# Modulated trunk of retention, gated FFN, pooling and top-2 mixture of experts

A Trainium2 kernel in Tile, and a series of changes to it. Each change is traced through the code, then its result is given.

The kernel runs 256 tokens through a retention layer, a gated FFN, windowed pooling, a top-2 mixture of 8 experts and a final norm. Weights stream by DMA from the sync queue into the buffers of `ring`; ScalarE and VectorE split most of them into float32r parts `hi` and `lo`, and TensorE adds the partial products up in PSUM banks. The expert part walks 56 `BLOCKS` that interleave wide and narrow experts: each trip computes gate and up products, runs the down product of two blocks earlier, and calls `step()` to fit in the gathers and combines of other experts. Tiles share slots by tag, a slot passes on when every access of its tile is done, and semaphores are generated from the recorded accesses. `behind` adds issue-order edges after chosen instructions of the same engine.

## The inputs

The reference program's inputs, by name, type and shape:

~~~text
x: float32 [1, 256, 1024]
c: float32 [1, 1024]
ada_w: float32 [2, 1024, 6144]
ada_b: float32 [2, 6144]
norm_gain: float32 [2, 2, 1024]
ret_w_in: float32 [1, 1024, 6144]
ret_gn_gain: float32 [1, 2048]
ret_w_out: float32 [1, 2048, 1024]
ffn_w_gate: float32 [1, 1024, 2816]
ffn_w_up: float32 [1, 1024, 2816]
ffn_w_down: float32 [1, 2816, 1024]
pool_w: float32 [1, 4, 256, 256]
pool_b: float32 [1, 4, 256]
pool_scale: float32 [1, 1024]
moe_router: float32 [1, 1024, 8]
moe_w_gate: float32 [1, 8, 1024, 3584]
moe_w_up: float32 [1, 8, 1024, 3584]
moe_w_down: float32 [1, 8, 3584, 1024]
final_norm_gain: float32 [1024]
~~~

## The kernel

This version passes the check below.

~~~python
import math
from collections import deque
from contextlib import ExitStack, contextmanager, nullcontext
import concourse.bass as bass
import concourse.tile as tile
from concourse import mybir
from concourse.bass import ds
from concourse._compat import with_exitstack
F = mybir.dt.float32
R = mybir.dt.float32r
I32 = mybir.dt.int32
AF = mybir.ActivationFunctionType
ALU = mybir.AluOpType
AX = mybir.AxisListType
PSUM = bass.MemoryType.PSUM
SP = mybir.EngineType.SP
P = 128
D = 1024
KD = D // P
T = 256
TB = T // P
EPS = 1e-6
NH = 4
DV = 512
DFF = 2816
NFB = DFF // 256
NE = 8
DFE = 3584
NJ = DFE // 512
WINDOWS = (2, 4, 8, 16)
C_GAIN, C_ADAB, C_PB, C_PS, C_FG, C_GN, C_RT = 0, 32, 128, 136, 144, 152, 168
N_COLS = C_RT + 64
K_ID, K_TRI, K_IOTA, K_LOW, K_DM = 0, 128, 256, 384, 448
K_CS = K_DM + NH * 384
K_BAND = K_CS + 2 * TB * P
N_CONST = K_BAND + 4 * 384
W_FIRST = (8, 4, 0, 2)
W_REST = (5, 9, 1, 3, 6, 10, 7, 11)
N_RAW, N_SPL, N_E8, N_OHT = 6, 3, 4, 4
HALF = P // 2
N_WIDE = 3
WIDE = tuple(0 < p <= N_WIDE for p in range(NE))
_wide = iter([(p, j) for p in range(1, N_WIDE + 1) for j in range(NJ)])
_narrow = iter([(p, j) for p in range(N_WIDE + 1, NE) for j in range(NJ)])
BLOCKS = [(0, j) for j in range(NJ)] + [next(_wide if t % 7 in (0, 2, 4) else _narrow) for t in range(7 * NJ)]
assert len(set(BLOCKS)) == NE * NJ and BLOCKS[-1] == (NE - 1, NJ - 1)
ALWAYS = math.inf
SPARE = ((8, "a8", 2, 2), (11, "kd", 1, 3), (12, "qk", 1, 10), (12, "cb", 1, ALWAYS), (9, "T_l", 1, ALWAYS))
ADA_B, ADA_O, ADA_F = (1, 1, 1, 1, 1, 1, 1, 1), (3, 3, 0, 0), (0, 0, 4, 4, 3, 3, 3, 3, 3, 3, 0)
@with_exitstack
def trunk(ctx, tc, x, cols, c_row, const, ada_0, ada, w_0, w_in, w_out, f_gu, f_dn, pool_w, m_g, m_u, m_d, out):
    nc = tc.nc
    cst = ctx.enter_context(tc.tile_pool(name="cst", bufs=1))
    act = ctx.enter_context(tc.tile_pool(name="act", bufs=1))
    sm = ctx.enter_context(tc.tile_pool(name="sm", bufs=3))
    psA = ctx.enter_context(tc.tile_pool(name="psA", bufs=6, space=PSUM))
    psT = ctx.enter_context(tc.tile_pool(name="psT", bufs=2, space=PSUM))
    def bank():
        return psA.tile([P, 512], F, tag="a", name="bank")
    def tbank():
        return psT.tile([P, 512], F, tag="t", name="tbank")
    def buf(tag, shape, bufs=1, dt=F, name=None):
        return act.tile([P] + shape, dt, tag=tag, name=name or tag, bufs=bufs)
    def w2(shape, name, dt=F):
        return buf("w2", shape, 4, dt, name)
    c1 = act.tile([1, D], F, tag="g_row", name="c1", bufs=1)
    nc.sync.dma_start(c1, c_row)
    xs = cst.tile([P, TB, D], F, name="xs")
    for b in range(TB):
        nc.sync.dma_start(xs[:, b], x[b * P:(b + 1) * P, :])
    kp = cst.tile([P, K_DM], F, name="kp")
    ident = kp[:, K_ID:K_ID + P]
    col = cst.tile([P, N_COLS], F, name="col")
    nc.sync.dma_start(ident, const[:, K_ID:K_ID + P])
    ada_first = act.tile([P, 2048], F, tag="raw", name="raw", bufs=N_RAW)
    nc.sync.dma_start(ada_first, ada_0[0])
    nc.sync.dma_start(col, cols)
    one = cst.tile([P, 1], F, name="one")
    nc.vector.memset(one, 1.0)
    ones = one.to_broadcast([P, P])
    fold = cst.tile([P, HALF], F, name="fold")
    nc.vector.tensor_add(fold, ident[:, 0:HALF], ident[:, HALF:P])
    cb = buf("cb", [2048])[:, :D]
    silu_c = nc.scalar.activation(c1, c1, AF.Silu)
    for h in range(2):
        ps = tbank()
        nc.tensor.matmul(ps, one[0:1].to_broadcast([1, P]), c1[:, 512 * h:512 * (h + 1)], start=True, stop=True)
        nc.vector.tensor_copy(cb[:, 512 * h:512 * (h + 1)], ps)
    def split(hi, lo, src):
        return nc.scalar.activation(hi, src, AF.Copy), nc.vector.tensor_sub(lo, src, hi.bitcast(F))
    @contextmanager
    def behind(*instructions):
        with ExitStack() as s:
            for i in instructions:
                s.enter_context(tc.issue_after(i.ins))
            yield
    ring = deque([("raw", N_RAW, ALWAYS)] * N_RAW)
    def load(src, in_halves=False):
        tag, bufs, uses = ring.popleft()
        if uses > 1:
            ring.append((tag, bufs, uses - 1))
        t = buf(tag, [2048], bufs, name="raw")
        n = 1024 if in_halves else 2048
        for c in range(0, 2048, n):
            nc.sync.dma_start(t[:, c:c + n], src[:, c:c + n])
        return t
    def weights(src, step=2048, held=((), (), (), ()), in_halves=False):
        parts, splits = [], []
        for h in range(0, src.shape[1], 2048):
            t = load(src[:, h:h + 2048], in_halves)
            hi = buf("w_hi", [2048], N_SPL, R)
            lo = buf("w_lo", [2048], N_SPL, R)
            for c in range(0, 2048, step):
                strip = slice(c, c + step)
                with behind(*held[len(splits)]):
                    splits.append(split(hi[:, strip], lo[:, strip], t[:, strip]))
            parts.append((hi, lo))
        def at(c, n=512):
            hi, lo = parts[c // 2048]
            return hi[:, c % 2048:c % 2048 + n], lo[:, c % 2048:c % 2048 + n]
        at.splits = splits
        return at
    def mm3(ps, xh, xl, wh, wl, start, stop):
        nc.tensor.matmul(ps, xh, wh, start=start, stop=False)
        nc.tensor.matmul(ps, xh, wl, start=False, stop=False)
        nc.tensor.matmul(ps, xl, wh, start=False, stop=stop)
    mod = cst.tile([P, 96], F, name="mod")
    def ada_sums(src, ms, w=None):
        if w is None:
            w = load(src)
        for s, m in zip((w[:, :D], w[:, D:]), ms):
            nc.vector.scalar_tensor_tensor(s, s, 1.0, cb, op0=ALU.mult, op1=ALU.mult, accum_out=mod[:, m:m + 1])
    ada_done = 0
    def ada_next(n):
        nonlocal ada_done
        for _ in range(n):
            if ada_done < 40:
                m = 16 + 2 * ada_done
                ada_sums(ada[ada_done], (m, m + 1))
                ada_done += 1
                if m % 8 == 6:
                    s = slice(m - 6, m + 2)
                    nc.vector.tensor_add(mod[:, s], mod[:, s], col[:, C_ADAB + m - 6:C_ADAB + m + 2])
    def mcol(l, m):
        return mod[:, 48 * l + 8 * m:48 * l + 8 * m + 8]
    def row_to(ps, cols4):
        for i in range(4):
            nc.tensor.transpose(ps[:, i * P:(i + 1) * P], cols4[:, i:i + 1].to_broadcast([P, P]), ident)
    def row(r, cols8):
        for h in range(0, KD, 4):
            ps = tbank()
            row_to(ps, cols8[:, h:h + 4])
            nc.scalar.activation(r[:, h * P:(h + 4) * P], ps, AF.Copy)
        return r
    def gain_of(l, i):
        c = C_GAIN + (2 * l + i) * KD
        return col[:, c:c + KD]
    def acol(l, s, gain):
        a = cst.tile([P, KD], F, name=f"acol{l}{s}")
        nc.vector.scalar_tensor_tensor(a, mcol(l, s + 1), 1.0, gain, op0=ALU.add, op1=ALU.mult)
        return a
    def rstd_of(ss, scale, n=1):
        v = sm.tile([P, n], F, tag="var", name="var")
        nc.vector.tensor_scalar(v, ss, scale, EPS, op0=ALU.mult, op1=ALU.add)
        s = sm.tile([P, n], F, tag="sd", name="sd")
        root = nc.scalar.activation(s, v, AF.Sqrt)
        r = sm.tile([P, n], F, tag="rstd", name="rstd")
        nc.vector.reciprocal(r, s)
        return r, root
    def norm_scale(b, junk):
        ss = sm.tile([P, 2], F, tag="ss", name="ss")
        for n in range(2):
            c = slice(512 * n, 512 * (n + 1))
            nc.scalar.activation(junk[:, c], xs[:, b, c], AF.Square, accum_out=ss[:, n:n + 1])
        v = sm.tile([P, 1], F, tag="ssum", name="ssum")
        nc.vector.tensor_add(v, ss[:, 0:1], ss[:, 1:2])
        return rstd_of(v, 1.0 / D)
    def table(func, after):
        t = sm.tile([P, 1], F, tag="tab", name="tab")
        nc.scalar.activation(t, after, func, scale=0.0)
    def normed(xn, b):
        rs, root = norm_scale(b, xn[:, b])
        return root, nc.vector.tensor_scalar_mul(xn[:, b], xs[:, b], rs), rs
    def hT_parts():
        return buf("T_h", [KD, T], dt=R), buf("T_l", [KD, T], dt=R)
    def mod_f(vector, out, ps, a, s, k):
        if vector:
            nc.vector.tensor_scalar(out, ps, a[:, k:k + 1], s[:, k:k + 1], op0=ALU.mult, op1=ALU.add)
        else:
            nc.scalar.activation(out, ps, AF.Identity, scale=a[:, k:k + 1], bias=s[:, k:k + 1])
    def mod_T(hi, lo, ps, a, s, k, vector=False):
        t = w2([ps.shape[1]], "hT_f")
        mod_f(vector, t, ps, a, s, k)
        return split(hi, lo, t)
    def transpose4(src):
        ps = tbank()
        for i in range(4):
            nc.tensor.transpose(ps[:, i * P:(i + 1) * P], src[:, i * P:(i + 1) * P], ident)
        return ps
    def tok(b):
        return slice(b * P, (b + 1) * P)
    with behind(silu_c):
        table(AF.Sqrt, one)
    xn = buf("a8", [TB, D], 2, name="xn")
    for b in range(TB):
        normed(xn, b)
    hh, hl = hT_parts()
    a1 = cst.tile([P, KD], F, name="a1")
    xT = buf("e8", [KD, T], N_E8, name="xT")
    for b in range(TB):
        for g in range(0, KD, 4):
            ps = transpose4(xn[:, b, g * P:(g + 4) * P])
            nc.scalar.activation(xT[:, g:g + 4, tok(b)], ps.rearrange("p (c t) -> p c t", c=4), AF.Copy)
    scale1 = cst.tile([P, KD], F, name="scale1")
    nc.vector.tensor_scalar(scale1, col[:, C_ADAB + 8:C_ADAB + 16], 1.0, None, op0=ALU.add)
    first = [[tbank() for _ in range(TB)]] + [[bank() for _ in range(TB)] for _ in range(3)]
    for k in range(KD):
        ada_sums(ada_0[k], (k, 8 + k), None if k else ada_first)
        nc.scalar.activation(mod[:, k:k + 1], mod[:, k:k + 1], AF.Identity, bias=col[:, C_ADAB + k:C_ADAB + k + 1])
        nc.vector.scalar_tensor_tensor(a1[:, k:k + 1], mod[:, 8 + k:9 + k], scale1[:, k:k + 1], gain_of(0, 0)[:, k:k + 1],
                                       op0=ALU.add, op1=ALU.mult)
        h_k = mod_T(hh[:, k], hl[:, k], xT[:, k], a1, mod, k)
        at = weights(w_0[k], 1024, held=((), h_k))
        for f in range(4):
            wh, wl = at(512 * f)
            for b in range(TB):
                mm3(first[f][b], hh[:, k, tok(b)], hl[:, k, tok(b)], wh, wl, k == 0, k == KD - 1)
    kd = buf("kd", [K_BAND - K_DM])
    nc.sync.dma_start(kd, const[:, K_DM:K_BAND])
    nc.sync.dma_start(kp[:, P:K_DM], const[:, P:K_DM])
    def rotary(pss):
        for b in range(TB):
            c0 = K_CS - K_DM + 2 * P * b
            cs = kd[:, c0:c0 + 2 * P].rearrange("p (s o d) -> p s o d", s=2, o=1)
            psv = pss[b].rearrange("p (a d) -> p a d", d=P)
            pc = w2([2, 2, P], "rot_c")
            qs = w2([2, 2, P], "rot_s")
            for d, i in ((pc, 0), (qs, 1)):
                nc.vector.tensor_mul(d.rearrange("p h s d -> p (h s) d"), psv, cs[:, i].to_broadcast([P, 4, P]))
            o = w2([2, 2, P], "rot_o")
            nc.vector.tensor_sub(o[:, :, 0], pc[:, :, 0], qs[:, :, 1])
            nc.vector.tensor_add(o[:, :, 1], qs[:, :, 0], pc[:, :, 1])
            ps = transpose4(o.rearrange("p h s d -> p (h s d)"))
            yield b, ps.rearrange("p (c t) -> p c t", c=4)
    def win_done(f, pss, st):
        if f < 4:
            if f < 2:
                st["qk"] = buf("qk", [2, 4, T])
            d = st["qk"][:, f // 2]
            for b, ps in rotary(pss):
                nc.scalar.activation(d[:, :, tok(b)], ps, AF.Copy)
        else:
            h = f % 4
            if f"vy{h}" not in st:
                st[f"vy{h}"] = buf("a8", [2, TB, DV], 2)
            for b in range(TB):
                if f < 8:
                    nc.scalar.activation(st[f"vy{h}"][:, 0, b], pss[b], AF.Copy)
                else:
                    nc.scalar.activation(st[f"vy{h}"][:, 1, b], pss[b], AF.Silu)
    def scores(h, st):
        ps = tbank()
        i0 = 2 * (h % 2)
        q, k = st["qk"][:, 0], st["qk"][:, 1]
        for i in (i0, i0 + 1):
            nc.tensor.matmul(ps[:, 0:256], k[:, i, 0:P], q[:, i, :], start=(i == i0), stop=(i > i0))
        for i in (i0, i0 + 1):
            nc.tensor.matmul(ps[:, 256:384], k[:, i, P:T], q[:, i, P:T], start=(i == i0), stop=(i > i0))
        s = st[f"s{h}"] = buf("dT", [384], 2, name="sT")
        nc.vector.tensor_mul(s, ps[:, 0:384], kd[:, 384 * h:384 * (h + 1)])
    def attend(h, st):
        s, vy = st[f"s{h}"], st[f"vy{h}"]
        v, y = vy[:, 0], vy[:, 1]
        yT = st[f"yT{h}"] = buf("e8", [2, 4, T], N_E8, R, name="yT")
        os = []
        mv = sm.tile([P, TB, 2], F, tag="mv", name="mv")
        for b in range(TB):
            o = bank()
            nc.tensor.matmul(o, s[:, tok(b)], v[:, 0], start=True, stop=(b == 0))
            if b:
                nc.tensor.matmul(o, s[:, 256:384], v[:, 1], start=False, stop=True)
            bn = sm.tile([P, 6], F, tag="bn", name="bn")
            nc.vector.bn_stats(bn, o)
            nc.vector.bn_aggr(mv[:, b], bn)
            nc.vector.scalar_tensor_tensor(y[:, b], o, mv[:, b, 0:1], y[:, b], op0=ALU.subtract, op1=ALU.mult)
        rs, _ = rstd_of(mv[:, :, 1], 1.0, TB)
        for b in range(TB):
            nc.scalar.activation(y[:, b], y[:, b], AF.Copy, scale=rs[:, b:b + 1])
            ps = transpose4(y[:, b])
            for i in range(4):
                gain = col[:, C_GN + 4 * h + i:C_GN + 4 * h + i + 1]
                p1, hi = ps[:, i * P:(i + 1) * P], yT[:, 0, i, tok(b)]
                nc.scalar.activation(hi, p1, AF.Copy, scale=gain)
                nc.vector.scalar_tensor_tensor(yT[:, 1, i, tok(b)], p1, gain, hi.bitcast(F),
                                               op0=ALU.mult, op1=ALU.subtract)
    def residual(b, h, ps, grow):
        c = slice(512 * h, 512 * (h + 1))
        t = w2([512], "res")
        nc.vector.tensor_mul(t, ps, grow[:, c])
        return nc.vector.tensor_add(xs[:, b, c], xs[:, b, c], t)
    st = {}
    for f, pss in zip(W_FIRST, first):
        win_done(f, pss, st)
    scores(0, st)
    scores(1, st)
    after = {0: [(attend, 0)], 2: [(attend, 1)], 4: [(scores, 2), (scores, 3)], 6: [(attend, 2)], 7: [(attend, 3)]}
    for i, f in enumerate(W_REST):
        at = weights(w_in[i])
        pss = [bank() for _ in range(TB)]
        for k in range(KD):
            wh, wl = at(512 * k)
            for b in range(TB):
                mm3(pss[b], hh[:, k, tok(b)], hl[:, k, tok(b)], wh, wl, k == 0, k == KD - 1)
        win_done(f, pss, st)
        for fn, h in after.get(i, []):
            fn(h, st)
        ada_next(ADA_B[i])
    g_row = row(buf("g_row", [D]), mcol(0, 2))
    acc = [[bank() for _ in range(2)] for _ in range(TB)]
    for h in range(NH):
        yT = st[f"yT{h}"]
        at = weights(w_out[h])
        last = h == NH - 1
        steps = [(i, b) for i in range(4) for b in range(TB)]
        if last:
            steps = [(i, b) for b in range(TB) for i in range(4)]
        for i, b in steps:
            for n in range(2):
                wh, wl = at(1024 * i + 512 * n)
                mm3(acc[b][n], yT[:, 0, i, tok(b)], yT[:, 1, i, tok(b)], wh, wl, h == 0 and i == 0, last and i == 3)
        ada_next(ADA_O[h])
    ring.extend([("e8", N_E8, ALWAYS)] * N_E8)
    xn = buf("a8", [TB, D], 2, name="xn")
    hh, hl = hT_parts()
    a = acol(0, 3, gain_of(0, 1))
    for n in range(2):
        residual(0, n, acc[0][n], g_row)
    for b in range(TB):
        root, scaled, _ = normed(xn, b)
        if b == 0:
            with behind(scaled):
                for n in range(2):
                    added = residual(1, n, acc[1][n], g_row)
            early, late = (root, scaled), (root, added)
        else:
            with behind(root):
                table(AF.Silu, xs[:, b, 0:1])
        for g in range(0, KD, 4):
            ps = transpose4(xn[:, b, g * P:(g + 4) * P])
            for i in range(4):
                k = g + i
                h_done = mod_T(hh[:, k, tok(b)], hl[:, k, tok(b)], ps[:, i * P:(i + 1) * P], a, mcol(0, 3), k, i % 2)
    acc = [[bank() for _ in range(2)] for _ in range(TB)]
    def ffn_T(hd):
        ps = tbank().rearrange("p (c t) -> p c t", c=2)
        for b in range(TB):
            for c in range(2):
                nc.tensor.transpose(ps[:, c, tok(b)], hd[:, b, c * P:(c + 1) * P], ident)
        th = buf("dT", [2, 2, T], 2, R, name="dT")
        split(th[:, 0], th[:, 1], ps)
        return th
    def gu_block(j, hd_before):
        at = weights(f_gu[j], **{} if j else dict(step=1024, held=(early, early, late, late)))
        hd = w2([TB, 256], "ffn_h")
        pss = [bank() for _ in range(TB)]
        th = None
        steps = [(b, k) for b in range(TB) for k in range(KD)] if j == 0 else [(b, k) for k in range(KD) for b in range(TB)]
        for i, (b, k) in enumerate(steps):
            if i == 8 and j:
                th = ffn_T(hd_before)
            wh, wl = at(512 * k)
            mm3(pss[b], hh[:, k, tok(b)], hl[:, k, tok(b)], wh, wl, k == 0, k == KD - 1)
        for b in range(TB):
            sg = w2([256], "sg")
            nc.scalar.activation(sg, pss[b][:, 0:256], AF.Silu)
            nc.vector.tensor_mul(hd[:, b], pss[b][:, 256:512], sg)
        return hd, th
    def down_weights(j):
        return weights(f_dn[:, 2048 * j:2048 * (j + 1)])
    def down_block(j, at, th, c, b):
        for n in range(2):
            wh, wl = at(1024 * c + 512 * n)
            mm3(acc[b][n], th[:, 0, c, tok(b)], th[:, 1, c, tok(b)], wh, wl, j == 0 and c == 0, j == NFB - 1 and c == 1)
    hd = None
    for j in range(NFB):
        hd, th = gu_block(j, hd)
        if 0 < j < NFB - 1:
            at = down_weights(j - 1)
            for c in range(2):
                for b in range(TB):
                    down_block(j - 1, at, th, c, b)
        with behind(*h_done):
            ada_next(ADA_F[j])
        if j == 7:
            g_row = row(buf("g_row", [D]), mcol(0, 5))
            gs = cst.tile([P, KD], F, name="gs")
            nc.vector.tensor_mul(gs, mcol(1, 2), col[:, C_PS:C_PS + KD])
            gsb = cst.tile([P, KD], F, name="gsb")
            nc.vector.tensor_mul(gsb, gs, col[:, C_PB:C_PB + KD])
            r = buf("qk", [2, D], name="pool_rows")
            gs_row, gsb_row = row(r[:, 0], gs), row(r[:, 1], gsb)
            a_p, s_p = acol(1, 0, gain_of(1, 0)), mcol(1, 0)
        if j == 9:
            assert ada_done == 40
            a_m, s_m = acol(1, 3, gain_of(1, 1)), mcol(1, 3)
            rt0 = col[:, C_RT:C_RT + NE * KD].rearrange("p (k e) -> p k e", e=NE)
            rt = cst.tile([P, KD, NE], F, name="rt")
            nc.vector.tensor_mul(rt, rt0, a_m.rearrange("p (k o) -> p k o", o=1).to_broadcast([P, KD, NE]))
            ps = tbank()
            for k in range(KD):
                nc.tensor.matmul(ps[:, 0:NE], s_m[:, k:k + 1].to_broadcast([P, P]), rt0[:, k],
                                 start=(k == 0), stop=(k == KD - 1))
            lg0 = cst.tile([P, NE], F, name="lg0")
            nc.vector.tensor_copy(lg0, ps[:, 0:NE])
    table(AF.Sqrt, hd[:, 1, 0:1])
    last = [(NFB - 2, down_weights(NFB - 2), th)]
    kb = buf("cb", [2048], name="kb")[:, :N_CONST - K_BAND]
    nc.sync.dma_start(kb, const[:, K_BAND:N_CONST])
    wp = load(pool_w)
    for h in range(2):
        w = wp[:, 1024 * h:1024 * (h + 1)].rearrange("p (g i c) -> p g i c", g=2, i=2)
        s = gs_row[:, 512 * h:512 * (h + 1)].rearrange("p (g o c) -> p g o c", g=2, o=1)
        nc.vector.tensor_mul(w, w, s.to_broadcast([P, 2, 2, 256]))
    last.append((NFB - 1, down_weights(NFB - 1), ffn_T(hd)))
    for b in range(TB):
        for j, at, th in last:
            for c in range(2):
                down_block(j, at, th, c, b)
    xn = buf("T_l", [TB, D], name="xn_p")
    hT = buf("a8", [TB, KD, P], 2, name="hT_p")
    hw = buf("kd", [TB, D], name="hw")
    for b in range(TB):
        for n in range(2):
            residual(b, n, acc[b][n], g_row)
        chain_end = normed(xn, b)[0]
        nc.vector.tensor_add(xs[:, b], xs[:, b], gsb_row)
    xT = []
    def turn_xs(b):
        xT.append(buf("dT", [KD, P], 2, name="xT_r"))
        for g in range(0, KD, 4):
            ps = transpose4(xs[:, b, g * P:(g + 4) * P])
            nc.scalar.activation(xT[b][:, g:g + 4], ps.rearrange("p (c t) -> p c t", c=4), AF.Copy)
    def band(ps, n, rows, src, start, stop):
        for i in range(2):
            g = 2 * n + i
            nc.tensor.matmul(ps[:, 256 * i:256 * (i + 1)], kb[:, 384 * g:384 * (g + 1)][:, rows],
                             src[:, 256 * g:256 * (g + 1)], start=(start and i == 0), stop=(stop and i == 1))
    for b in range(TB):
        pooled = [bank() for _ in range(2)]
        for g in range(0, KD, 4):
            ps = transpose4(xn[:, b, g * P:(g + 4) * P])
            for i in range(4):
                mod_f(i % 2, hT[:, b, g + i], ps[:, i * P:(i + 1) * P], a_p, s_p, g + i)
        if b:
            for n in range(2):
                band(pooled[n], n, slice(2 * P, 3 * P), hw[:, 0], True, False)
            turn_xs(0)
        for n in range(2):
            ps = bank()
            for g in (2 * n, 2 * n + 1):
                o, o2 = 256 * (g % 2), 512 * (g % 2)
                for i in range(2):
                    nc.tensor.matmul(ps[:, o:o + 256], hT[:, b, 2 * g + i],
                                     wp[:, 1024 * n + o2 + 256 * i:1024 * n + o2 + 256 * (i + 1)], start=(i == 0), stop=(i == 1))
            nc.scalar.activation(hw[:, b, 512 * n:512 * (n + 1)], ps, AF.Copy)
        for n in range(2):
            band(pooled[n], n, slice(b * P, (b + 1) * P), hw[:, b], b == 0, True)
            c = slice(512 * n, 512 * (n + 1))
            nc.vector.tensor_add(xs[:, b, c], xs[:, b, c], pooled[n])
    lg = cst.tile([P, TB, NE], F, name="lg")
    xn = buf("T_h", [TB, D], name="xn_m")
    turn_xs(1)
    rs = []
    for b in range(TB):
        rs.append(normed(xn, b)[2])
        ps = tbank()
        for k in range(KD):
            nc.tensor.matmul(ps[0:NE, 0:P], rt[:, k], xT[b][:, k], start=(k == 0), stop=(k == KD - 1))
        lT = act.tile([NE, P], F, tag="ohT", name="lT", bufs=N_OHT)
        nc.scalar.activation(lT, ps[0:NE, 0:P], AF.Copy)
        ps = tbank()
        turned = nc.tensor.transpose(ps[:, 0:NE], lT, ident[0:NE, 0:NE])
        nc.vector.scalar_tensor_tensor(lg[:, b], ps[:, 0:NE], rs[b], lg0, op0=ALU.mult, op1=ALU.add)
    def small(shape, name):
        return cst.tile([P] + shape, F, name=name)
    lg_j = lg.rearrange("p b (o e) -> p b o e", o=1).to_broadcast([P, TB, NE, NE])
    lg_e = lg.rearrange("p b (e o) -> p b e o", o=1).to_broadcast([P, TB, NE, NE])
    above = buf("oh", [TB, NE, 2, NE], name="above")
    gt, eq = above[:, :, :, 0], above[:, :, :, 1]
    low = kp[:, K_LOW:K_LOW + 64].rearrange("p (o e j) -> p o e j", o=1, e=NE).to_broadcast([P, TB, NE, NE])
    nc.vector.tensor_tensor(eq, lg_j, lg_e, op=ALU.is_equal)
    nc.vector.tensor_tensor(gt, lg_j, lg_e, op=ALU.is_gt)
    nc.vector.tensor_mul(eq, eq, low)
    sel = small([TB, NE], "sel")
    nc.vector.tensor_reduce(sel, above.rearrange("p b e i j -> p b e (i j)"), axis=AX.X, op=ALU.add)
    nc.vector.tensor_scalar(sel, sel, 2.0, None, op0=ALU.is_lt)
    n_blocks = NE * NJ
    expert = [0] + [None] * (NE - 1)
    def sources():
        def rows(a, i):
            p, j = BLOCKS[i]
            if p == 0:
                return a[j * P:(j + 1) * P, :]
            if expert[p] is None:
                expert[p] = nc.values_load(place_i[0:1, p - 1:p], engines=[SP], min_val=1, max_val=NE - 1,
                                           skip_runtime_bounds_check_because="a permutation of 1 to 7")
            return a[ds((expert[p] * NJ + j) * P, P), :]
        for i in range(n_blocks + 2):
            if i < n_blocks:
                yield rows(m_g, i)
                yield rows(m_u, i)
            if i > 1:
                yield rows(m_d, i - 2)
    srcs = sources()
    once = [ring[i][:2] + (1,) for i in range(2)]
    ring.rotate(-2)
    for place, *spare in SPARE:
        ring.insert(place, tuple(spare))
    ring.extendleft(reversed(once))
    with behind(chain_end):
        coming = weights(next(srcs), 1024)
    ps = tbank()
    wh, _ = coming(0)
    with behind(turned):
        for _ in range(8):
            nc.tensor.matmul(ps, wh[:, 0:P], wh, start=True, stop=True)
    ps = tbank()
    tri = kp[:, K_TRI:K_TRI + P]
    nc.tensor.matmul(ps[:, 0:8], tri, sel[:, 0], start=True, stop=True)
    nc.tensor.matmul(ps[:, 8:16], tri, sel[:, 1], start=True, stop=False)
    nc.tensor.matmul(ps[:, 8:16], ones, sel[:, 0], start=False, stop=True)
    slot = small([TB, NE], "slot")
    nc.vector.tensor_copy(slot, ps[:, 0:16].rearrange("p (b e) -> p b e", b=TB))
    iota = kp[:, K_IOTA:K_IOTA + P]
    def gating():
        mx = small([TB], "mx")
        nc.vector.tensor_reduce(mx, lg, axis=AX.X, op=ALU.max)
        gate = small([TB, NE], "gate")
        bc = lambda a: a.rearrange("p (b o) -> p b o", o=1).to_broadcast([P, TB, NE])
        nc.vector.tensor_sub(gate, lg, bc(mx))
        nc.scalar.activation(gate, gate, AF.Exp)
        nc.vector.tensor_mul(gate, gate, sel)
        den = small([TB], "den")
        nc.vector.tensor_reduce(den, gate, axis=AX.X, op=ALU.add)
        nc.vector.reciprocal(den, den)
        nc.vector.tensor_mul(gate, gate, bc(den))
        return gate, row(buf("g_row", [D], name="g2_row"), mcol(1, 5))
    def ordering():
        N = NE - 1
        ps = tbank()
        for b in range(TB):
            nc.tensor.matmul(ps[:, 0:NE], ones, sel[:, b], start=(b == 0), stop=(b == TB - 1))
        cnt = small([NE], "cnt")
        nc.vector.tensor_copy(cnt, ps[:, 0:NE])
        cj = cnt[:, 1:].rearrange("p (o j) -> p o j", o=1).to_broadcast([P, N, N])
        ce = cnt[:, 1:].rearrange("p (e o) -> p e o", o=1).to_broadcast([P, N, N])
        tmp = buf("oh", [4 * N * N], name="tmp")
        over = tmp[:, 0:2 * N * N].rearrange("p (e i j) -> p e i j", e=N, i=2)
        nc.vector.tensor_tensor(over[:, :, 1], cj, ce, op=ALU.is_equal)
        nc.vector.tensor_tensor(over[:, :, 0], cj, ce, op=ALU.is_gt)
        lower = kp[:, K_LOW:K_LOW + 64].rearrange("p (e j) -> p e j", e=NE)[:, 1:, 1:]
        nc.vector.tensor_mul(over[:, :, 1], over[:, :, 1], lower)
        rank = small([N], "rank")
        nc.vector.tensor_reduce(rank, over.rearrange("p e i j -> p e (i j)"), axis=AX.X, op=ALU.add)
        at = tmp[:, 2 * N * N:3 * N * N].rearrange("p (r e) -> p r e", r=N)
        nc.vector.tensor_tensor(at, rank.rearrange("p (o e) -> p o e", o=1).to_broadcast([P, N, N]),
                                iota[:, 0:N].rearrange("p (r o) -> p r o", o=1).to_broadcast([P, N, N]), op=ALU.is_equal)
        part = tmp[:, 3 * N * N:].rearrange("p (r e) -> p r e", r=N)
        def take(a, out):
            nc.vector.tensor_mul(part, at, a.rearrange("p (o e) -> p o e", o=1).to_broadcast([P, N, N]))
            nc.vector.tensor_reduce(out, part, axis=AX.X, op=ALU.add)
        place = small([N], "place")
        take(iota[:, 1:NE], place)
        place_i = cst.tile([P, N], I32, name="place_i")
        nc.vector.tensor_copy(place_i, place)
        placed = []
        for name, a in (("slot", slot), ("sel", sel), ("gate", gate)):
            t = small([TB, N], name + "_p")
            for b in range(TB):
                take(a[:, b, 1:], t[:, b])
            placed.append(t)
        room = small([NE], "room")
        nc.vector.memset(room[:, 0:1], float(HALF))
        nc.vector.tensor_scalar(room[:, 1:], rank, float(N_WIDE), float(HALF), op0=ALU.is_lt, op1=ALU.mult)
        nc.vector.tensor_scalar(room[:, 1:], room[:, 1:], float(HALF), None, op0=ALU.add)
        more = small([NE], "more")
        nc.vector.tensor_sub(more, cnt, room)
        most = small([1], "most")
        nc.vector.tensor_reduce(most, more, axis=AX.X, op=ALU.max)
        nc.vector.tensor_scalar(most, most, 0.0, None, op0=ALU.max)
        most_i = cst.tile([P, 1], I32, name="most_i")
        nc.vector.tensor_copy(most_i, most)
        return place_i, placed, room, most_i
    def one_hot(slots, sels, narrow):
        oh = buf("oh", [TB, P])
        for b in range(TB):
            if narrow:
                nc.vector.tensor_scalar(oh[:, b].rearrange("p (o s) -> p o s", o=2),
                                        iota[:, 0:HALF].rearrange("p (o s) -> p o s", o=1).to_broadcast([P, 2, HALF]),
                                        slots[b], sels[b], op0=ALU.is_equal, op1=ALU.mult)
            else:
                nc.vector.tensor_scalar(oh[:, b], iota, slots[b], sels[b], op0=ALU.is_equal, op1=ALU.mult)
        return oh
    def prepare(xe, slots, sels, narrow=False, quick=False):
        oh = None
        ohT = buf("ohT", [T], N_OHT, R)
        ns = HALF if narrow else P
        per = 512 // ns
        def gather(n):
            nonlocal oh
            if n == 0:
                oh = one_hot(slots, sels, narrow)
            ps = tbank()
            t = w2([per, ns], "xe_f")
            for i in range(per):
                c = slice(P * (per * n + i), P * (per * n + i + 1))
                for b in range(TB):
                    nc.tensor.matmul(ps[:, i * ns:(i + 1) * ns], xn[:, b, c], oh[:, b, 0:ns], start=(b == 0), stop=(b == TB - 1))
            for i in range(per):
                mod_f(quick and i % 2, t[:, i], ps[:, i * ns:(i + 1) * ns], a_m, s_m, per * n + i)
            if narrow:
                split(xe[:, :, 0], xe[:, :, 1], t)
            else:
                split(xe[:, 0, per * n:per * (n + 1)], xe[:, 1, per * n:per * (n + 1)], t)
        def back():
            ps = tbank()
            for b in range(TB):
                nc.tensor.transpose(ps[:, tok(b)], oh[:, b], ident)
            nc.scalar.activation(ohT, ps[:, 0:T], AF.Copy)
        return xe, ohT, [lambda n=n: gather(n) for n in range(KD // per)] + [back]
    def mm2(ps, x, wh, wl, start, stop):
        nc.tensor.matmul(ps, x, wh, start=start, stop=False)
        nc.tensor.matmul(ps, x, wl, start=False, stop=stop)
    def up(at, xe, narrow=False):
        ps = bank()
        for k in range(KD):
            wh, wl = at(512 * k)
            if narrow:
                mm2(ps, xe[:, k], wh, wl, k == 0, k == KD - 1)
            else:
                mm3(ps, xe[:, 0, k], xe[:, 1, k], wh, wl, k == 0, k == KD - 1)
        return ps
    def hidden(pg, pu):
        sg = w2([512], "sg")
        nc.scalar.activation(sg, pg, AF.Silu)
        hd = w2([512], "moe_h")
        nc.vector.tensor_mul(hd, pu, sg)
        return hd
    def moe_T(hd):
        ps = transpose4(hd)
        th = buf("dT", [2, 4, P], 2, R, name="dT")
        split(th[:, 0], th[:, 1], ps.rearrange("p (c t) -> p c t", c=4))
        return th
    def take_out(ps, name):
        t = w2([512], name)
        nc.scalar.activation(t, ps, AF.Copy)
        return t
    def fold_T(gu):
        ps = tbank().rearrange("p (g c t) -> p g c t", g=2, c=4)
        for i, a in enumerate(gu):
            for c in range(4):
                nc.tensor.matmul(ps[:, i, c], a[:, c * P:(c + 1) * P], fold, start=True, stop=True)
        sg = w2([4, HALF], "sg_n")
        nc.scalar.activation(sg, ps[:, 0], AF.Silu)
        hd = w2([4, HALF], "h_n")
        nc.vector.tensor_mul(hd, ps[:, 1], sg)
        th = buf("dT", [4, 2, HALF], 2, R, name="dT")
        split(th[:, :, 0], th[:, :, 1], hd)
        return th
    def down(at, th, ye, first, last, narrow=False):
        for c in range(4):
            for n in range(2):
                wh, wl = at(1024 * c + 512 * n)
                if narrow:
                    mm2(ye[n], th[:, c], wh, wl, first and c == 0, last and c == 3)
                else:
                    mm3(ye[n], th[:, 0, c], th[:, 1, c], wh, wl, first and c == 0, last and c == 3)
    def combine(ye, ohT, gates, g2_row, last=False):
        yp = buf("kd", [1 if last else 2, D], dt=F if last else R, name="yp")
        def take(n):
            c = slice(512 * n, 512 * (n + 1))
            t = yp[:, 0, c] if last else w2([512], "y_g")
            nc.vector.tensor_mul(t, ye[n], g2_row[:, c])
            if not last:
                split(yp[:, 0, c], yp[:, 1, c], t)
        def give(n, b):
            c = slice(512 * n, 512 * (n + 1))
            ps = tbank()
            if last:
                nc.tensor.matmul(ps, ohT[:, tok(b)].bitcast(F), yp[:, 0, c], start=True, stop=True)
            else:
                nc.tensor.matmul(ps, ohT[:, tok(b)], yp[:, 0, c], start=True, stop=False)
                nc.tensor.matmul(ps, ohT[:, tok(b)], yp[:, 1, c], start=False, stop=True)
            nc.vector.scalar_tensor_tensor(xs[:, b, c], ps, gates[b], xs[:, b, c], op0=ALU.mult, op1=ALU.add)
        return [lambda: (take(0), take(1))] + [lambda n=n, b=b: give(n, b) for n in range(2) for b in range(TB)]
    pick = lambda a, e: [a[:, b, e:e + 1] for b in range(TB)]
    xe_n = buf("a8", [2, KD, 2, HALF], 2, R, name="xe_n")
    xe_of = lambda p: buf("a8", [2, KD, P], 2, R, name="xe") if WIDE[p] else xe_n[:, (p > 0) * (p + 1) % 2]
    ready = {0: prepare(xe_of(0), pick(slot, 0), pick(sel, 0), True, True)}
    for run in ready[0][2]:
        run()
    def behind_next():
        return behind(*coming.splits[len(coming.splits) // 2]) if coming else nullcontext()
    def advance():
        nonlocal coming
        at, src = coming, next(srcs, None)
        coming = None if src is None else weights(src)
        return at
    steps, first_steps = [], []
    def step():
        if first_steps or steps:
            (first_steps or steps).pop(0)()
    def turned_of(i, parts):
        return moe_T(parts) if WIDE[BLOCKS[i][0]] else fold_T(parts)
    def picked(a, placed, p):
        return pick(a, 0) if p == 0 else pick(placed, p - 1)
    outs, ths = {}, {}
    def down_of(i):
        p, j = BLOCKS[i]
        if j == 0:
            outs[p] = [bank(), bank()]
        down(advance(), ths.pop(i), outs[p], j == 0, j == NJ - 1, not WIDE[p])
        if j == NJ - 1 and p < NE - 1:
            while steps:
                steps.pop(0)()
            steps.extend(combine(outs[p], ready[p][1], picked(gate, gate_p, p), g2_row))
            steps.pop(0)()
    def prepare_next(p):
        ready[p] = prepare(xe_of(p), pick(slot_p, p - 1), pick(sel_p, p - 1), not WIDE[p])
        first_steps.extend(ready[p][2])
    mid = None
    for i, (p, j) in enumerate(BLOCKS):
        wide = WIDE[p]
        pg = up(advance(), ready[p][0], not wide)
        with behind_next():
            if not wide:
                g_out = take_out(pg, "g_out")
            if i:
                ths[i - 1] = turned_of(i - 1, mid)
            step()
        pu = up(advance(), ready[p][0], not wide)
        with behind_next():
            mid = hidden(pg, pu) if wide else (g_out, take_out(pu, "u_out"))
            if p == 0 and j == 4:
                prepare_next(1)
            if p == 0 and j == 5:
                prepare_next(N_WIDE + 1)
            if wide and j == NJ - 1 and p < N_WIDE or not wide and j == 4 and N_WIDE < p < NE - 1:
                prepare_next(p + 1)
            step()
        if i > 1:
            down_of(i - 2)
            step()
        if i == 0:
            gate, g2_row = gating()
            place_i, (slot_p, sel_p, gate_p), room, most_i = ordering()
        if i == n_blocks - 8:
            f_row = row(buf("qk", [D], name="f_row"), col[:, C_FG:C_FG + KD])
    ths[n_blocks - 1] = turned_of(n_blocks - 1, mid)
    down_of(n_blocks - 2)
    while steps:
        step()
    last = coming
    down_of(n_blocks - 1)
    steps += combine(outs[NE - 1], ready[NE - 1][1], picked(gate, gate_p, NE - 1), g2_row, True)
    with behind(last.splits[-1][0]):
        table(AF.Sqrt, xs[:, 0, 0:1])
    while steps:
        step()
    def finish():
        for b in range(TB):
            o = buf("a8", [D], 2, name="o")
            rs, _ = norm_scale(b, o)
            for c in (slice(0, 512), slice(512, 1024)):
                nc.vector.scalar_tensor_tensor(o[:, c], xs[:, b, c], rs, f_row[:, c], op0=ALU.mult, op1=ALU.mult)
                nc.sync.dma_start(out[b * P:(b + 1) * P, c], o[:, c])
    finish()
    most = nc.values_load(most_i[0:1, 0:1], min_val=0, max_val=T,
                          skip_runtime_bounds_check_because="a count of 256 tokens at most")
    with tc.If(most > 0):
        slot2 = cst.tile([P, TB, NE], F, name="slot2")
        nc.vector.tensor_sub(slot2, slot, room.rearrange("p (o e) -> p o e", o=1).to_broadcast([P, TB, NE]))
        with tc.For_i(0, NE, 1) as e:
            se = sm.tile([P, TB, 1], F, tag="slot_e", name="slot_e")
            nc.vector.tensor_copy(se, slot2[:, :, ds(e, 1)])
            ge = sm.tile([P, TB, 1], F, tag="gate_e", name="gate_e")
            nc.vector.tensor_copy(ge, gate[:, :, ds(e, 1)])
            sl = sm.tile([P, TB, 1], F, tag="sel_e", name="sel_e")
            nc.vector.tensor_copy(sl, sel[:, :, ds(e, 1)])
            xe, ohT, steps = prepare(buf("a8", [2, KD, P], 2, R, name="xe"), [se[:, b] for b in range(TB)],
                                     [sl[:, b] for b in range(TB)])
            for step in steps:
                step()
            ye = [bank(), bank()]
            for j in range(NJ):
                at = ds((e * NJ + j) * P, P)
                hd = hidden(up(weights(m_g[at, :]), xe), up(weights(m_u[at, :]), xe))
                down(weights(m_d[at, :]), moe_T(hd), ye, j == 0, j == NJ - 1)
            for step in combine(ye, ohT, [ge[:, b] for b in range(TB)], g2_row):
                step()
        finish()
def _constants():
    import numpy as np
    f32 = np.float32
    k = np.zeros((P, N_CONST), f32)
    k[:, K_ID:K_ID + P] = np.eye(P)
    k[:, K_TRI:K_TRI + P] = np.triu(np.ones((P, P)), 1)
    k[:, K_IOTA:K_IOTA + P] = np.arange(P)
    k[:, K_LOW:K_LOW + 64] = np.tril(np.ones((NE, NE)), -1).reshape(1, 64)
    t = np.arange(T)
    for g, w in enumerate(WINDOWS):
        m = ((t[None, :] >= t[:, None]) & (t[None, :] - t[:, None] < w)) / np.minimum(t + 1, w)[None, :].astype(np.float64)
        m = m - np.eye(T)
        o = K_BAND + 384 * g
        k[:, o:o + 128] = m[:P, :P]
        k[:, o + 128:o + 256] = m[P:, P:]
        k[:, o + 256:o + 384] = m[:P, P:]
    for h in range(NH):
        lg = np.log1p(-np.exp2(-5.0 - h))
        d = t[None, :] - t[:, None]
        m = np.where(d >= 0, np.exp(lg * np.maximum(d, 0)), 0.0) * 256 ** -0.5
        o = K_DM + 384 * h
        k[:, o:o + 256] = m[:P, :]
        k[:, o + 256:o + 384] = m[P:, P:]
    half = 128
    inv = f32(10000.0) ** (-np.arange(half, dtype=f32) / f32(half))
    ang = (t.astype(f32)[:, None] * inv[None, :]).astype(np.float64)
    for b in range(TB):
        o = K_CS + 2 * P * b
        k[:, o:o + P] = np.cos(ang[b * P:(b + 1) * P])
        k[:, o + P:o + 2 * P] = np.sin(ang[b * P:(b + 1) * P])
    return k
def _layout(i):
    import numpy as np
    A = {n: np.asarray(a) for n, a in i.items()}
    def cols(a):
        return np.ascontiguousarray(a.reshape(-1, P).T)
    def tiles(w, width):
        kk, n = w.shape[0] // P, w.shape[1] // width
        return w.reshape(kk, P, n, width).transpose(2, 1, 0, 3)
    r = {"x": A["x"].reshape(T, D)}
    router = A["moe_router"][0].reshape(KD, P, NE).transpose(1, 0, 2).reshape(P, KD * NE)
    r["cols"] = np.concatenate([cols(A[n]) for n in ("norm_gain", "ada_b", "pool_b", "pool_scale",
                                                     "final_norm_gain", "ret_gn_gain")] + [router], 1)
    r["c_row"] = A["c"].reshape(1, D)
    r["const"] = _constants()
    w = A["ada_w"].transpose(0, 2, 1).reshape(96, P, D)
    r["ada_0"] = w[:16].reshape(2, KD, P, D).transpose(1, 2, 0, 3).reshape(KD, P, 2048)
    r["ada"] = w[16:].reshape(40, 2, P, D).transpose(0, 2, 1, 3).reshape(40, P, 2048)
    w = A["ret_w_in"][0].reshape(KD, P, 12, 512)
    r["w_0"] = w[:, :, list(W_FIRST)].reshape(KD, P, 2048)
    r["w_in"] = w[:, :, list(W_REST)].transpose(2, 1, 0, 3).reshape(8, P, 4096)
    r["w_out"] = A["ret_w_out"][0].reshape(4, 4, P, D).transpose(0, 2, 1, 3).reshape(4, P, 4096)
    r["f_gu"] = np.concatenate([tiles(A[n][0], 256) for n in ("ffn_w_gate", "ffn_w_up")], 3).reshape(NFB, P, 4096)
    r["f_dn"] = A["ffn_w_down"][0].reshape(22, P, D).transpose(1, 0, 2).reshape(P, 22 * D)
    r["pool_w"] = A["pool_w"][0].reshape(4, 2, P, 256).transpose(2, 0, 1, 3).reshape(P, 2048)
    for n, s in (("m_g", "moe_w_gate"), ("m_u", "moe_w_up")):
        r[n] = A[s][0].reshape(NE, KD, P, NJ, 512).transpose(0, 3, 2, 1, 4).reshape(NE * NJ * P, 4096)
    r["m_d"] = A["moe_w_down"][0].reshape(NE, NJ, 4, P, D).transpose(0, 1, 3, 2, 4).reshape(NE * NJ * P, 4096)
    return {n: np.ascontiguousarray(a) for n, a in r.items()}
def kernel(**inputs):
    import concourse.bacc as _bacc
    from concourse.bass_utils import run_bass_kernel_spmd as _run
    nc = _bacc.Bacc("TRN2", target_bir_lowering=False, num_devices=1, dynamic_dma_scratch_size=1024)
    arrays, args = {}, []
    for name, a in _layout(inputs).items():
        arrays[f"in_{name}_dram"] = a
        args.append(nc.dram_tensor(f"in_{name}_dram", a.shape, mybir.dt.from_np(a.dtype), kind="ExternalInput").ap())
    args.append(nc.dram_tensor("out_0_dram", (T, D), F, kind="ExternalOutput").ap())
    with tile.TileContext(nc) as tc:
        trunk(tc, *args)
    r = _run(nc, [arrays], core_ids=[0])
    return r.results[0]["out_0_dram"].reshape(1, T, D)
~~~

## The check

Each version is built for the chip and then run in the instruction-level simulator with its race detector on. The run must end, and the outputs must be finite and agree with the reference within bounds. A version can fail by a data race (a PSUM bank conflict among them), a semaphore race, a deadlock, NaN or inf, wrong values, a read of memory that it has not written, or a refusal by the build. The simulator fills memory that was never written with NaN and refuses most reads of bytes that still belong to an earlier tile. Tile gives a tile its slot at its first write; tiles of one tag take their slots in the order in which the code first writes them, while other ready work may be reordered; a deadlock over slots is found when the kernel is built.

## Change 1, to the kernel above

~~~diff
--- before.py
+++ after.py
@@ -476,7 +476,7 @@
         ps = tbank()
         for k in range(KD):
             nc.tensor.matmul(ps[0:NE, 0:P], rt[:, k], xT[b][:, k], start=(k == 0), stop=(k == KD - 1))
-        lT = act.tile([NE, P], F, tag="ohT", name="lT", bufs=N_OHT)
+        lT = act.tile([NE, P], F, tag="ohT", name="lT", bufs=2)
         nc.scalar.activation(lT, ps[0:NE, 0:P], AF.Copy)
         ps = tbank()
         turned = nc.tensor.transpose(ps[:, 0:NE], lT, ident[0:NE, 0:NE])
@@ -485,7 +485,7 @@
         return cst.tile([P] + shape, F, name=name)
     lg_j = lg.rearrange("p b (o e) -> p b o e", o=1).to_broadcast([P, TB, NE, NE])
     lg_e = lg.rearrange("p b (e o) -> p b e o", o=1).to_broadcast([P, TB, NE, NE])
-    above = buf("oh", [TB, NE, 2, NE], name="above")
+    above = small([TB, NE, 2, NE], "above")
     gt, eq = above[:, :, :, 0], above[:, :, :, 1]
     low = kp[:, K_LOW:K_LOW + 64].rearrange("p (o e j) -> p o e j", o=1, e=NE).to_broadcast([P, TB, NE, NE])
     nc.vector.tensor_tensor(eq, lg_j, lg_e, op=ALU.is_equal)
~~~

The change requests `lT` under tag "ohT" with `bufs=2` instead of `N_OHT`, and moves `above` from the one-slot tag "oh" to a tile of its own in `cst`. Two things are to be checked: whether tag "ohT" still gives every later `ohT` tile the slot it needs when its requests name different `bufs`, and whether `cst` has room for `above` for the whole kernel.

`lT = act.tile([NE, P], F, tag="ohT", name="lT", bufs=2)` is requested for `b` of 0 and 1, before any expert is prepared. The next request of that tag in `act` comes from the first `prepare`, at `ready = {0: prepare(`: `ohT = buf("ohT", [T], N_OHT, R)`, and `N_OHT` is 4. A tag stands for one set of slots in its pool, and that set has one size. It was set to 2, so the request for 4 contradicts it and is refused as the code is traced.

`above` has 2 × 8 × 2 × 8 floats, 1,024 bytes per partition. With four "ohT" slots `act` takes 214,016 bytes, `cst` 12,928 and `sm` 1,056, together 228,000. The Trainium skill's page "SBUF — State Buffer" gives 224 KiB, 229,376 bytes, and `dynamic_dma_scratch_size=1024` leaves no more than 352. "oh" keeps its 1,024 bytes for `one_hot`, so `above` does not fit. This second fault is met later, because a pool's size is known only after its last request.

Verdict: the build refuses it.

Result: the version was refused by the build.

~~~text
AssertionError: In a pool, same tags must have the same bufs, align_bytes and offset, but bufs 4 != 2 or align_bytes 32 != 32 or offset None != None for ohT
  line 871, in kernel: trunk(tc, *args)
  line 699, in trunk: ready = {0: prepare(xe_of(0), pick(slot, 0), pick(sel, 0), True, True)}
  line 606, in prepare: ohT = buf("ohT", [T], N_OHT, R)
  line 63, in buf: return act.tile([P] + shape, dt, tag=tag, name=name or tag, bufs=bufs)
~~~

## Change 2, to the kernel above

~~~diff
--- before.py
+++ after.py
@@ -562,10 +562,10 @@
         nc.vector.tensor_mul(over[:, :, 1], over[:, :, 1], lower)
         rank = small([N], "rank")
         nc.vector.tensor_reduce(rank, over.rearrange("p e i j -> p e (i j)"), axis=AX.X, op=ALU.add)
-        at = tmp[:, 2 * N * N:3 * N * N].rearrange("p (r e) -> p r e", r=N)
+        at = w2([N, N], "at")
         nc.vector.tensor_tensor(at, rank.rearrange("p (o e) -> p o e", o=1).to_broadcast([P, N, N]),
                                 iota[:, 0:N].rearrange("p (r o) -> p r o", o=1).to_broadcast([P, N, N]), op=ALU.is_equal)
-        part = tmp[:, 3 * N * N:].rearrange("p (r e) -> p r e", r=N)
+        part = w2([N, N], "part")
         def take(a, out):
             nc.vector.tensor_mul(part, at, a.rearrange("p (o e) -> p o e", o=1).to_broadcast([P, N, N]))
             nc.vector.tensor_reduce(out, part, axis=AX.X, op=ALU.add)
@@ -602,7 +602,7 @@
                 nc.vector.tensor_scalar(oh[:, b], iota, slots[b], sels[b], op0=ALU.is_equal, op1=ALU.mult)
         return oh
     def prepare(xe, slots, sels, narrow=False, quick=False):
-        oh = None
+        oh = one_hot(slots, sels, narrow)
         ohT = buf("ohT", [T], N_OHT, R)
         ns = HALF if narrow else P
         per = 512 // ns
~~~

The change moves `at` and `part` in `ordering` from `tmp` to two "w2" tiles, and has `prepare` call `one_hot` at once, with the call in `gather(0)` kept. Two things are to be checked: whether the four "w2" slots suffice while `g_out` and `u_out` are live, and whether every reader of the previous "oh" tile precedes, in code order, the `one_hot` call in `prepare`.

Tag "w2" has 4 slots of 2,048 bytes; `at` and `part` need 196 bytes each. `ordering` runs at `i == 0`, with `first_steps` and `steps` empty, so only block 0's `g_out` and `u_out` are live, and `at` and `part` take the other two slots. Block 1's `g_out` and `sg_n` may get these. The seventh `take` ends their use, and every `take` needs only values computed earlier in the code. `h_n` then gets one of these two slots or one that the matmuls of `fold_T` free.

"oh" has 1 slot. `prepare` writes a tile that nothing reads, free after its two writes; `gather(0)` writes another, read by the gathers and `back`. A wide expert has 3 such steps, a narrow one 2. Between the `prepare_next` points of neighbouring blocks lie 3 calls of `step()`, which pops `first_steps` first, so blocks 4 and 5 do not overlap; the other such points lie 3 or more blocks apart. `above` is last read for `sel`, before the first `prepare`; expert 0's steps run before the loop, `tmp` is read only inside `ordering`, and the overflow loop runs all steps after each `prepare`.

Verdict: it passes the check.

Result: the version passed the check.

## Change 3, to the kernel above

~~~diff
--- before.py
+++ after.py
@@ -216,7 +216,7 @@
     first = [[tbank() for _ in range(TB)]] + [[bank() for _ in range(TB)] for _ in range(3)]
     for k in range(KD):
         ada_sums(ada_0[k], (k, 8 + k), None if k else ada_first)
-        nc.scalar.activation(mod[:, k:k + 1], mod[:, k:k + 1], AF.Identity, bias=col[:, C_ADAB + k:C_ADAB + k + 1])
+        nc.gpsimd.tensor_add(mod[:, k:k + 1], mod[:, k:k + 1], col[:, C_ADAB + k:C_ADAB + k + 1])
         nc.vector.scalar_tensor_tensor(a1[:, k:k + 1], mod[:, 8 + k:9 + k], scale1[:, k:k + 1], gain_of(0, 0)[:, k:k + 1],
                                        op0=ALU.add, op1=ALU.mult)
         h_k = mod_T(hh[:, k], hl[:, k], xT[:, k], a1, mod, k)
@@ -433,7 +433,7 @@
         for n in range(2):
             residual(b, n, acc[b][n], g_row)
         chain_end = normed(xn, b)[0]
-        nc.vector.tensor_add(xs[:, b], xs[:, b], gsb_row)
+        nc.gpsimd.tensor_add(xs[:, b], xs[:, b], gsb_row)
     xT = []
     def turn_xs(b):
         xT.append(buf("dT", [KD, P], 2, name="xT_r"))
~~~

The change moves two additions to GpSimd: the bias added to `mod` columns 0 to 7, formerly on ScalarE, and the addition of `gsb_row` to `xs[:, b]`, formerly on VectorE. Two things are to be checked: whether all operands of both additions lie in SBUF, and whether each addition is ordered after the earlier accesses of `mod` and `xs` and before the later ones on other engines.

The first addition takes `mod[:, k:k + 1]` and a column of `col`, both tiles of `cst`. The second takes `xs[:, b]`, also in `cst`, and `gsb_row`, half of the "qk" tile `r` in `act`. Neither pool is in PSUM, which the Trainium skill's page "GPSIMD Engine Reference" says GpSimd cannot access. By the same page each core works on its own 16 partitions, and both additions are elementwise, so no core reads what another wrote.

Column `k` of `mod` is written by `ada_sums` on VectorE through `accum_out`, updated by GpSimd, then read by `mod_T` on ScalarE as `bias=s[:, k:k + 1]`. These accesses of one tile give a dependency with its semaphore at both borders; `a1` reads column `8 + k`, which GpSimd never writes.

On `xs[:, b]`, two `residual` writes, two Square reads and the `tensor_scalar_mul` of `normed` come first, and GpSimd waits for them. The `pooled[n]` additions and the transposes of `turn_xs` wait for GpSimd. The single "qk" slot stays held until `gsb_row` has been read.

Verdict: it passes the check.

Result: the version passed the check.

## Change 4, to the kernel above

~~~diff
--- before.py
+++ after.py
@@ -692,7 +692,7 @@
                 nc.tensor.matmul(ps, ohT[:, tok(b)], yp[:, 0, c], start=True, stop=False)
                 nc.tensor.matmul(ps, ohT[:, tok(b)], yp[:, 1, c], start=False, stop=True)
             nc.vector.scalar_tensor_tensor(xs[:, b, c], ps, gates[b], xs[:, b, c], op0=ALU.mult, op1=ALU.add)
-        return [lambda: (take(0), take(1))] + [lambda n=n, b=b: give(n, b) for n in range(2) for b in range(TB)]
+        return [lambda: take(0), lambda: (give(0, 0), take(1)), lambda: give(0, 1), lambda: give(1, 0), lambda: give(1, 1)]
     pick = lambda a, e: [a[:, b, e:e + 1] for b in range(TB)]
     xe_n = buf("a8", [2, KD, 2, HALF], 2, R, name="xe_n")
     xe_of = lambda p: buf("a8", [2, KD, P], 2, R, name="xe") if WIDE[p] else xe_n[:, (p > 0) * (p + 1) % 2]
@@ -721,10 +721,7 @@
             outs[p] = [bank(), bank()]
         down(advance(), ths.pop(i), outs[p], j == 0, j == NJ - 1, not WIDE[p])
         if j == NJ - 1 and p < NE - 1:
-            while steps:
-                steps.pop(0)()
             steps.extend(combine(outs[p], ready[p][1], picked(gate, gate_p, p), g2_row))
-            steps.pop(0)()
     def prepare_next(p):
         ready[p] = prepare(xe_of(p), pick(slot_p, p - 1), pick(sel_p, p - 1), not WIDE[p])
         first_steps.extend(ready[p][2])
@@ -741,21 +738,20 @@
         pu = up(advance(), ready[p][0], not wide)
         with behind_next():
             mid = hidden(pg, pu) if wide else (g_out, take_out(pu, "u_out"))
-            if p == 0 and j == 4:
-                prepare_next(1)
-            if p == 0 and j == 5:
-                prepare_next(N_WIDE + 1)
-            if wide and j == NJ - 1 and p < N_WIDE or not wide and j == 4 and N_WIDE < p < NE - 1:
-                prepare_next(p + 1)
             step()
         if i > 1:
             down_of(i - 2)
-            step()
         if i == 0:
             gate, g2_row = gating()
             place_i, (slot_p, sel_p, gate_p), room, most_i = ordering()
         if i == n_blocks - 8:
             f_row = row(buf("qk", [D], name="f_row"), col[:, C_FG:C_FG + KD])
+        if p == 0 and j == 4:
+            prepare_next(1)
+        if p == 0 and j == 5:
+            prepare_next(N_WIDE + 1)
+        if wide and j == NJ - 1 and p < N_WIDE or not wide and j == 4 and N_WIDE < p < NE - 1:
+            prepare_next(p + 1)
     ths[n_blocks - 1] = turned_of(n_blocks - 1, mid)
     down_of(n_blocks - 2)
     while steps:
~~~

The change regroups `combine`'s steps, removes the draining and immediate first step in `down_of` and one `step()` per block, and calls `prepare_next` at the block's end. Two things are to be checked: whether each new `bank()` finds one of `psA`'s six slots released without waiting on a `take` queued behind it, and whether `prepare_next`'s gathers fill `xe` before the first `up` reads it.

`psA` has 6 slots, and the `outs` of one open wide and one open narrow expert hold 4. In block 21, (1, 6), `down_of(19)` finishes place 4 and queues its `combine`; the block's end adds place 2's three steps, which `step` pops first. Block 22 spends both `step()` calls on gathers, and `down_of(20)` opens `outs[5]`. So `outs[1]`, `outs[4]` and `outs[5]` fill all 6 slots when block 23, (2, 0), reaches `pg = up(`.

`outs[5]` is open and `outs[1]` needs `down_of(21)`, later in block 23. `outs[4]` needs `take(0)`, in block 23's second `step()`, where `behind_next()` issues it after the second split of the coming `m_d` weights. "w_hi" has 3 slots: `m_g`'s two halves, read by `pg`'s matmuls, and `m_u`'s first half. `m_u`'s second half and then `m_d`'s wait for `pg`'s matmuls, these wait for a bank, and the bank waits for `take(0)`: a closed circle.

Place 2's two gathers stand in block 22, before block 23's `up` reads its `xe`, so that place holds.

Verdict: it deadlocks.

Result: the version deadlocked.

~~~text
DeadlockException: Deadlock detected!
Tile bank_6168 (needed by I-6169, InstMatmult from kernel.py::124) is waiting for a slot of tag 'a' of pool 'psA' (bufs=6); all of that tag's slots are held by bank_4572, bank_4573, bank_4688, bank_4689, bank_6123, bank_6124.
Tile w_hi_6164 (needed by I-6166, InstActivation from kernel.py::90) is waiting for a slot of tag 'w_hi' (without tag= or offset=, a tile's tag is its name) of pool 'act' (bufs=3); all of that tag's slots are held by w_hi_6130, w_hi_6136, w_hi_6158.
Tile raw_6411 (needed by I-6412, InstDMACopy from kernel.py::105) is waiting for a slot of tag 'raw' (without tag= or offset=, a tile's tag is its name) of pool 'act' (bufs=6); all of that tag's slots are held by raw_6162, raw_6213, raw_6219, raw_6258, raw_6377, raw_6383.
[cut]
~~~
